# A change to a kernel

A Trainium2 kernel in raw Bass. Each change is traced through the code before it is run; then its result is given, and at the end why.

## The inputs

From the reference program:

~~~python
D_MODEL = 1024
BATCH = 1
SEQ = 1024
DEPTH = 1
DEC_BATCH = 1
DEC_SEQ = 256
PAST_LEN = 128
D_MIX = D_MODEL
HEAD_DIM = 64
D_ATTN = D_MIX // 2
N_HEADS = D_ATTN // HEAD_DIM
N_KV_HEADS = 2
Q_PER_KV = N_HEADS // N_KV_HEADS
D_KV = N_KV_HEADS * HEAD_DIM
D_CONV = D_MIX - D_ATTN
CONV_WIDTH = 31
CONV_PAD = CONV_WIDTH // 2
D_IN = D_ATTN + 2 * D_KV + 2 * D_CONV
N_EXPERTS = 16
CAPACITY_FACTOR = 2
D_EXPERT = D_MODEL
GRID_W = 64
ROPE_THETA = 10000.0
ROPE_AXIS_DIM = HEAD_DIM // 2
Q_BLOCK = 128
EPS = 1e-6
kernel_name = "hybrid_conformer_axialgqa_ec_moe_encoder"
_drawn_inputs = setup_inputs
def setup_inputs(seed: int = 0) -> dict:
    key = jax.random.key(seed)
    ks = jax.random.split(key, 24)
    f32 = jnp.float32
    nrm = lambda k, shape, sc: jax.random.normal(k, shape, f32) * sc
    D = D_MODEL
    return {
        "x_prompt": nrm(ks[0], (BATCH, SEQ, D), 1.0),
        "x_sample": nrm(ks[1], (DEC_BATCH, DEC_SEQ, D), 1.0),
        "c_prompt": nrm(ks[2], (BATCH, D), 1.0),
        "c_sample": nrm(ks[3], (DEC_BATCH, D), 1.0),
        "ada_w": nrm(ks[4], (DEPTH, D, 6 * D), 0.5 * D ** -0.5),
        "ada_b": nrm(ks[5], (DEPTH, 6 * D), 0.02),
        "norm_mix": 1.0 + nrm(ks[6], (DEPTH, D), 0.05),
        "w_in": nrm(ks[7], (DEPTH, D, D_IN), D ** -0.5),
        "q_norm": 1.0 + nrm(ks[8], (DEPTH, HEAD_DIM), 0.05),
        "k_norm": 1.0 + nrm(ks[9], (DEPTH, HEAD_DIM), 0.05),
        "conv_w": nrm(ks[10], (DEPTH, CONV_WIDTH, 1, D_CONV), CONV_WIDTH ** -0.5),
        "conv_b": nrm(ks[11], (DEPTH, D_CONV), 0.02),
        "conv_ln_g": 1.0 + nrm(ks[12], (DEPTH, D_CONV), 0.05),
        "conv_ln_b": nrm(ks[13], (DEPTH, D_CONV), 0.02),
        "w_out": nrm(ks[14], (DEPTH, D_MIX, D), D_MIX ** -0.5),
        "norm_ffn": 1.0 + nrm(ks[15], (DEPTH, D), 0.05),
        "w_router": nrm(ks[16], (DEPTH, D, N_EXPERTS), D ** -0.5),
        "w_gate": nrm(ks[17], (DEPTH, N_EXPERTS, D, D_EXPERT), D ** -0.5),
        "w_up": nrm(ks[18], (DEPTH, N_EXPERTS, D, D_EXPERT), D ** -0.5),
        "w_down": nrm(ks[19], (DEPTH, N_EXPERTS, D_EXPERT, D), D_EXPERT ** -0.5),
    }
def setup_inputs(seed=0):
    import zlib
    import numpy as np
    out = dict(_drawn_inputs(seed))
    spreads = {}
    factors = {'ada_b': 3.94,
     'norm_mix': 6.786,
     'q_norm': 8.0,
     'k_norm': 8.0,
     'conv_b': 8.0,
     'conv_ln_g': 7.046,
     'conv_ln_b': 8.0,
     'norm_ffn': 5.212}
    for name, (base, spread) in spreads.items():
        noise = np.random.default_rng([zlib.crc32(name.encode()), seed]).standard_normal(out[name].shape)
        drawn = base * np.exp(spread * noise) if base else spread * noise
        out[name] = __import__('jax').numpy.asarray(drawn.astype(out[name].dtype))
    for name, factor in factors.items():
        out[name] = (out[name] * factor).astype(out[name].dtype)
    return out
~~~

## The kernel

This version passes the check below. Parts that the changes do not touch are left out, as marked.

~~~python
from contextlib import ExitStack
import numpy as np
import concourse.bass as bass
from concourse import mybir
F32 = mybir.dt.float32
F32R = mybir.dt.float32r
U32 = mybir.dt.uint32
ACT = mybir.ActivationFunctionType
ALU = mybir.AluOpType
AX = mybir.AxisListType
P = 128
D = 1024
KC = D // P
SP_TOK, SS_TOK = 1024, 256
TOK = SP_TOK + SS_TOK
NT = TOK // P
NPAIR = NT // 2
HD = 64
NH = 8
NKV = 2
QPK = NH // NKV
DA = NH * HD
DKV = NKV * HD
DC = D - DA
CC = DC // P
TAPS = 31
PAD = TAPS // 2
D_IN = DA + 2 * DKV + 2 * DC
NQKV = DA + 2 * DKV
NE = 16
CAP_P = 2 * SP_TOK // NE
CAP_S = 2 * SS_TOK // NE
# ... lines 33 to 39 left out
C_SAMPLE = SP_TOK + 2 * PAD
C_LEN = C_SAMPLE + SS_TOK
# ... lines 42 to 49 left out
def encoder_layer(nc, x_p, x_s, c_p, c_s, ada_w, ada_b, norm_mix, w_in, q_norm, k_norm, conv_w, conv_b,
# ... lines 51 to 56 left out
    Z1 = small + 16384
    Z2 = Z1 + 81920
    Z3 = Z2 + 93184
    at = {"small": small}
    def put(name, shape, dt, offset):
        return nc.alloc_sbuf_tensor_at(name, shape, dt, offset=offset)
# ... lines 63 to 75 left out
    a2 = keep("a2", [P, KC, 2])
# ... lines 77 to 83 left out
    router = keep("router", [P, KC, NE])
# ... lines 85 to 102 left out
    gains = put("gains", [P, 2, HD], F32, Z3 + 2560)
    ngains = put("ngains", [P, 2, HD], F32, Z3 + 3072)
    cos_sb = put("cos_sb", [P, 8, HD // 2], F32, Z1 + 16384)
    sin_sb = put("sin_sb", [P, 8, HD // 2], F32, Z1 + 17408)
    q_st = put("q_st", [P, NT, NH, P], F32R, Z2)
    k_hi = put("k_hi", [P, NKV, TOK], F32R, Z2 + 40960)
    k_lo = put("k_lo", [P, NKV, TOK], F32R, Z2 + 51200)
    v_one = put("v_one", [P, NT, NKV, HD + 1], F32, Z2 + 61440)
    a_t = put("a_t", [P, CC, A_ROW], F32, Z2 + 71680)
    junk = put("junk", [P, D], F32, Z3 + 4096)
    qk = [put(f"qk{i}", [P, 10, HD], F32, Z3 + 8192 + 2560 * i) for i in range(2)]
    sq = put("sq", [P, 10, HD], F32, Z3 + 13312)
    rot1 = sq
    rot2 = put("rot2", [P, 10, HD], F32, Z3 + 15872)
    sig = put("sig", [P, 2, 2 * P], F32, Z3 + 18432)
    ada2 = [put(f"ada2_{i}", [P, KC, ADA_BLOCK], F32, o) for i, o in enumerate((Z1, Z1 + 32768, Z1 + 49152, Z1 + 65536))]
    diag = put("diag", [P, 2, 4, P], F32, Z1 + 32768)
    c_t = put("c_t", [P, CC, C_LEN], F32, Z3)
    w_out_sb = put("w_out_sb", [P, KC, D], F32, Z1)
    probs = put("probs", [P, 2, SP_TOK], F32, Z1 + 32768)
    probs_t = put("probs_t", [P, KC, QPK, P], F32, Z1 + 40960)
    mix_t = put("mix_t", [P, CC, TOK], F32, Z1 + 57344)
    q_now = put("q_now", [P, 2, P], F32R, Z1 + 77824)
    out_rows = put("out_rows", [P, QPK, HD], F32, Z1 + 78848)
    rsum = put("rsum", [P, QPK, 1], F32, Z1 + 79872)
    sq_c = [put(f"sq_c{i}", [P, CC, 512], F32, o) for i, o in enumerate((Z1 + 45056, Z1 + 32768))]
    rt_c = put("rt_c", [P, 512], F32, Z1 + 53248)
    rs_c = put("rs_c", [P, 512], F32, Z1 + 55296)
# ... lines 131 to 145 stand in the diff
    up_w_sb = put("up_w_sb", [P, NS, KC, MC], F32, Z2 + 32768)
    down_w_sb = put("down_w_sb", [P, NS, KC, MC], F32, Z1)
    xg_p = put("xg_p", [CAP_P, D], F32, Z1 + 32768)
    xg_s = put("xg_s", [CAP_S, D], F32, Z1 + 36864)
    ye_p = put("ye_p", [CAP_P, D], F32, Z1 + 40960)
    ye_s = put("ye_s", [CAP_S, D], F32, Z1 + 45056)
    xe_t = put("xe_t", [P, KC, CAP], F32, Z1 + 49152)
    hid = put("hid", [P, KC, CAP], F32, Z1 + 54272)
    y_t = put("y_t", [P, KC, CAP], F32, Z1 + 59392)
    sil = put("sil", [P, 2, CAP], F32, Z1 + 64512)
    with ExitStack() as ctx:
        two = [ctx.enter_context(nc.psum_tensor(f"banks{2 * i}", [P, 2, 512], F32)) for i in range(4)]
        def bank(k):
            return two[k // 2][:, k % 2, :]
        def sem(name):
            return ctx.enter_context(nc.semaphore(name))
# ... lines 162 to 167 left out
        w_out_loaded = sem("w_out_loaded")
# ... lines 169 to 205 left out
        conv_done = [sem(f"conv_done{c}") for c in range(CC)]
        q_copied = sem("q_copied")
# ... lines 208 to 216 left out
        out_copied = sem("out_copied")
        mean_ready = sem("mean_ready")
        centred = sem("centred")
        squared = sem("squared")
        var_ready = sem("var_ready")
        root_ready = sem("root_ready")
# ... lines 223 to 228 stand in the diff
        x1_ready = sem("x1_ready")
        x1_squared = sem("x1_squared")
        x1_root = sem("x1_root")
# ... lines 232 to 237 left out
        logits_ready = sem("logits_ready")
# ... lines 239 to 249 left out
        top_s_step = sem("top_s_step")
# ... lines 251 to 253 left out
        gate_w_loaded = [sem(f"gate_w_loaded{i}") for i in range(NS)]
        up_w_loaded = [sem(f"up_w_loaded{i}") for i in range(NS)]
        down_w_loaded = [sem(f"down_w_loaded{i}") for i in range(NS)]
# ... lines 257 to 286 left out
        def group(p):
            return 1 if p == NPAIR - 1 else 0
        def x_rows(p):
            src = x_s[0] if group(p) else x_p[0, 2 * P * p:2 * P * (p + 1), :]
            return src.rearrange("(a q) d -> q a d", q=P)
        def a_cols(p):
            return A_SAMPLE if group(p) else A_PROMPT + 2 * P * p
        def attention_phases():
            n = 0
            for t0, nt in ((0, SP_TOK // P), (SP_TOK // P, SS_TOK // P)):
                for j in range(NKV):
                    yield j, t0, nt, n
                    n += nt
        phases = list(attention_phases())
        STEPS = sum(ph[2] for ph in phases)
        HEADS_ALL = STEPS * QPK
        def steps_of(eng, nt, step):
            step(0, True, False)
            if nt > 2:
                with eng.Fori(1, nt - 1) as r:
                    step(r, False, False)
            step(nt - 1, False, True)
        def last_tile(i, l, first):
            j, t0, _, s0 = phases[i]
            if first:
                pj, pt0, pnt, _ = phases[i - 1]
                return s0 - 1, pt0 + pnt - 1, pj
            return l + (s0 - 1), l + (t0 - 1), j
# ... lines 315 to 320 stand in the diff
        @block.sync
        def _(sp):
            for r, src, n in ((ROW_C, c_p[0], KC), (ROW_C + KC, c_s[0], KC), (ROW_NMIX, norm_mix[0], KC),
                              (ROW_NFFN, norm_ffn[0], KC), (ROW_CB, conv_b[0], CC), (ROW_LG, ln_g[0], CC),
                              (ROW_LB, ln_b[0], CC), (ROW_AB, ada_b[0], 6 * KC)):
# ... lines 326 to 341 left out
            sp.dma_start(router[:, :, :], w_router[0].rearrange("(k q) e -> q k e", q=P)).then_inc(router_loaded, 16)
# ... lines 343 to 348 left out
            sp.wait_ge(qkv_ready, 2 * NT - 4)
            for b in range(ADA_FIRST, ADA_BLOCKS):
                i = b - ADA_FIRST
                if i == 1:
                    sp.wait_ge(qkv_ready, 2 * NT)
# ... lines 354 to 357 left out
            sp.dma_start(w_out_sb[:, :, :], w_out[0].rearrange("(k q) n -> q k n", q=P)).then_inc(w_out_loaded, 16)
            gate_view = w_gate[0].rearrange("e (k q) (s n) -> e s q k n", q=P, n=MC)
            up_view = w_up[0].rearrange("e (k q) (s n) -> e s q k n", q=P, n=MC)
            down_view = w_down[0].rearrange("e (k q) (s n) -> e s q k n", q=P, n=MC)
            for p in range(NPAIR):
                if p == 0:
                    sp.wait_ge(conv_out, 3 * CC)
                    sp.wait_ge(out_copied, STEPS + 1)
                else:
                    sp.wait_ge(x1_ready, 2 * p)
# ... lines 368 to 374 stand in the diff
                    dst_y = y_s[0] if group(p) else y_p[0, 2 * P * p:2 * P * (p + 1)]
                    dst_n = xn_s if group(p) else xn_p[2 * P * p:2 * P * (p + 1)]
                    sp.wait_ge(x1_ready, q + 1)
                    sp.dma_start(dst_y[P * a:P * (a + 1), :], x1[:, a, :]).then_inc(y_stored[a], 16)
# ... lines 379 to 384 stand in the diff
                for s in range(NS):
                    m = 2 * s + 1
                    sp.wait_ge(gate_ready, (e - 1) * KC + m + 1)
                    sp.dma_start(gate_w_sb[:, s], gate_view[e, s]).then_inc(gate_w_loaded[s], 16)
                    sp.wait_ge(up_ready, (e - 1) * KC + m + 1)
                    sp.dma_start(up_w_sb[:, s], up_view[e, s]).then_inc(up_w_loaded[s], 16)
                for s in range(NS):
# ... lines 392 to 395 left out
        def _(pool):
# ... lines 397 to 403 left out
            pool.memset(a_t[:, :, A_PROMPT + SP_TOK:A_SAMPLE], 0.0).then_inc(fills_made, 1)
            pool.memset(a_t[:, :, A_SAMPLE + SS_TOK:A_ROW], 0.0).then_inc(fills_made, 1)
            pool.memset(v_one[:, :, :, HD:HD + 1], 1.0).then_inc(fills_made, 1)
            for q in range(NT):
# ... lines 408 to 416 left out
                for b in range(2):
                    for g, h0, nh in ((0, 0, NH), (1, NH, NKV)):
# ... lines 419 to 423 left out
            pool.wait_ge(rows_ready, ADA_BLOCKS)
            def copy_q(n, h, t, head):
# ... lines 426 to 431 stand in the diff
            for i, (j, t0, nt, s0) in enumerate(phases):
                follow = (phases[i + 1][0], phases[i + 1][1]) if i + 1 < len(phases) else None
                def ahead(l, first, last):
                    n = (l + s0) * QPK
                    copy_q(n + 2, 2, l + t0, j * QPK + 2)
                    copy_q(n + 3, 3, l + t0, j * QPK + 3)
                    nxt = follow if last else (j, l + (t0 + 1))
                    if nxt is not None:
# ... lines 440 to 446 stand in the diff
                pool.wait_ge(mix_gated, q + 1)
                pool.tensor_tensor(x1[:, a, :], x1[:, a, :], x_again[:, a, :], ALU.add).then_inc(x1_ready, 1)
            def fetch(e, n):
                pool.tensor_copy(i_now[:, 0:1], i_top_p[:, bass.ds(e, 1)]).then_inc(idx_copied, 1)
                pool.tensor_copy(i_now[0:CAP_S, 1:2], i_top_s[0:CAP_S, bass.ds(e, 1)]).then_inc(idx_copied, 1)
# ... lines 452 to 454 left out
                pool.indirect_dma_start(xg_s[:, :], None, xn_s, bass.IndirectOffsetOnAxis(i_now[0:CAP_S, 1:2], axis=0)).then_inc(gathered, 16)
# ... lines 456 to 462 left out
            def expert(e, more):
# ... lines 464 to 467 left out
                pool.tensor_copy(i_now[0:CAP_S, 3:4], i_top_s[0:CAP_S, bass.ds(e, 1)]).then_inc(idx_copied, 1)
# ... lines 469 to 473 left out
                pool.indirect_dma_start(y_s[0], bass.IndirectOffsetOnAxis(i_now[0:CAP_S, 3:4], axis=0), ye_s[:, :], None,
# ... lines 475 to 481 left out
        def _(act):
            act.wait_ge(cols_ready, 1)
            act.activation(silu_c[:, :], cols[:, ROW_C:ROW_C + 2 * KC], ACT.Silu).then_inc(silu_ready, 1)
            def copy_rows(b):
# ... lines 486 to 488 left out
                act.activation(mod_rows[:, b % 2, :], bank(2 + b % 2)[0:2, :], ACT.Copy).then_inc(rows_copied, 1)
            for b in range(ADA_FIRST):
                copy_rows(b)
            def square_x(p):
# ... lines 493 to 500 left out
                act.activation(rt_x[:, :], ss_x[:, :], ACT.Sqrt, scale=1.0 / D, bias=eps_col[:, :]).then_inc(x_root, 1)
# ... lines 502 to 522 left out
            def copies(p, a):
# ... lines 524 to 528 left out
                act.activation(qk[a][:, 0:NH, :], bank(4 + a).rearrange("p (h d) -> p h d", h=NH), ACT.Copy).then_inc(qkv_copied, 1)
                act.wait_ge(qkv_ready, 2 * q + 2)
                act.activation(qk[a][:, NH:NH + NKV, :], bank(6 + a)[:, 0:DKV].rearrange("p (h d) -> p h d", h=NKV), ACT.Copy)
                act.activation(v_one[:, q, :, 0:HD], bank(6 + a)[:, DKV:2 * DKV].rearrange("p (h d) -> p h d", h=NKV),
                               ACT.Copy).then_inc(qkv_copied, 1)
# ... lines 534 to 573 left out
            for n in range(4):
                act.wait_ge(gate_rows_ready, n + 1)
                act.activation(gate1_row[:, n // 2, 512 * (n % 2):512 * (n % 2) + 512], bank(2 + n % 2), ACT.Copy).then_inc(gate_rows_copied, 1)
            act.sem_inc(turn_bank_free, 2)
            def exponent(n, h, nk):
                act.wait_ge(max_ready, n + 1)
                act.activation(probs[:, h % 2, 0:P * nk], two[h % 2][:, :, :].rearrange("p b n -> p (b n)")[:, 0:P * nk], ACT.Exp,
                               bias=negmax[:, h:h + 1]).then_inc(probs_ready, 1)
            def probs_out(n, h, nk):
                act.wait_ge(weighed, n + 1)
                for half in range(2):
                    act.wait_ge(turned, 2 * n + half + 1)
                    kk = nk // 2
                    act.activation(probs_t[:, kk * half:kk * half + kk, h, :],
                                   bank(4 + half)[:, 0:kk * P].rearrange("p (k q) -> p k q", k=kk), ACT.Copy).then_inc(turn_bank_free, 1)
            def mix_out(step, t, j):
                act.wait_ge(out_turned, step + 1)
                act.sem_inc(act_steps, 1)
                act.activation(mix_t[:, 2 * j:2 * j + 2, bass.ds(t * P, P)], bank(7)[:, 0:2 * P].rearrange("p (c q) -> p c q", c=2),
                               ACT.Copy).then_inc(out_copied, 1)
            def squares(s):
# ... lines 595 to 597 left out
                for c in range(CC):
                    act.wait_ge(centred, CC * s + c + 1)
                    act.activation(sq_c[s % 2][:, c, 0:n], c_t[:, c, o:o + n], ACT.Square).then_inc(squared, 1)
            def root(s):
                n = SPANS[s][1]
                act.wait_ge(var_ready, s + 1)
# ... lines 604 to 609 stand in the diff
                    n = (l + s0) * QPK
                    nxt_nk = nt if not last else phases[i + 1][2] if i + 1 < len(phases) else None
                    for h in range(QPK):
                        if h + 1 < QPK:
                            exponent(n + h + 1, h + 1, nt)
                        elif nxt_nk is not None:
                            exponent(n + QPK, 0, nxt_nk)
                        probs_out(n + h, h, nt)
                        if h == 2 and not (first and i == 0):
                            mix_out(*last_tile(i, l, first))
                if t0 == 0:
# ... lines 621 to 627 stand in the diff
            mix_out(*last_tile(len(phases) - 1, phases[-1][2], False))
            squares(1)
            squares(2)
            root(1)
            root(2)
            for s, (o, n) in enumerate(SPANS):
                for c in range(CC):
# ... lines 635 to 640 stand in the diff
                if q >= 2:
                    act.wait_ge(xn_stored[a], 16 * (q // 2))
                    act.wait_ge(t2_ready[1], 2 * ((q - 2) // 2) + 2)
                if q:
                    act.wait_ge(x1_recip, q)
                act.activation(xn2[:, a, :], x1[:, a, :], ACT.Square, accum_out=ss_x[:, 0:1]).then_inc(x1_squared, 1)
# ... lines 647 to 668 stand in the diff
                act.activation(aff[:, t0:t1, :], aff[:, t0:t1, :], ACT.Exp).then_inc(router_exp, 1)
            exp_logits(0, 0, SP_TOK // P)
            norm2(2 * NPAIR - 2)
# ... lines 672 to 674 left out
            exp_logits(1, SP_TOK // P, NT)
            def y_out(e, half):
                act.wait_ge(y_turned, 2 * e + half + 1)
                act.sem_inc(act_steps, 1)
                act.activation(ye_p[:, 512 * half:512 * half + 512], bank(6), ACT.Copy,
                               scale=g_top_p[:, bass.ds(e, 1)]).then_inc(ye_ready, 1)
                act.activation(ye_s[:, 512 * half:512 * half + 512], bank(7)[0:CAP_S, :], ACT.Copy,
                               scale=g_top_s[0:CAP_S, bass.ds(e, 1)]).then_inc(ye_ready, 1)
            act.wait_ge(top_ready, 4)
            act.sem_inc(ye_ready, 1)
            with act.Fori(0, NE) as e:
# ... lines 686 to 692 left out
        def _(pe):
# ... lines 694 to 799 left out
            pe.wait_ge(u_gated, CC * NPAIR)
# ... lines 801 to 804 left out
            pe.wait_ge(qkv_copied, 2 * NT)
# ... lines 806 to 821 left out
            def scores(n, h, j, t0, nk, first=False):
                pe.wait_ge(q_copied, n + 1)
# ... lines 824 to 832 left out
            def turn_probs(n, h, nk):
                pe.wait_ge(probs_ready, n + 1)
                kk = nk // 2
                for half in range(2):
                    pe.wait_ge(turn_bank_free, 2 * n + half + 1)
# ... lines 838 to 849 left out
            def turn_out(step):
                pe.wait_ge(out_divided, step + 2)
                pe.wait_ge(out_copied, step + 1)
# ... lines 853 to 856 left out
            def mean(s):
                o, n = SPANS[s]
                if s:
                    pe.wait_ge(centred, CC * s)
# ... lines 861 to 864 left out
            def variance(s):
                n = SPANS[s][1]
                pe.wait_ge(squared, CC * (s + 1))
# ... lines 868 to 870 left out
            pe.sem_inc(weighed, QPK)
            pe.sem_inc(out_divided, 1)
            pe.sem_inc(out_copied, 1)
# ... lines 874 to 876 left out
            for i, (j, t0, nt, s0) in enumerate(phases):
                def attend(l, first, last):
                    step = l + s0
                    n = step * QPK
                    ahead = (j, t0, nt) if not last else phases[i + 1][0:3] if i + 1 < len(phases) else None
                    behind = (j, t0, nt) if not first else phases[i - 1][0:3] if i else None
                    for h in range(QPK):
                        turn_probs(n + h, h, nt)
                        if h < 2:
                            scores(n + h + 2, h + 2, j, t0, nt)
                        elif ahead is not None:
                            scores(n + h + 2, h - 2, *ahead)
                        if h:
                            weigh(n + h - 1, step, h - 1, j, t0, nt)
                        elif behind is not None:
                            weigh(n - 1, step, QPK - 1, *behind)
                        if h == 2 and behind is not None:
                            turn_out(l + (s0 - 1))
                if t0 == 0:
                    steps_of(pe, nt, attend)
# ... lines 897 to 905 left out
            weigh(HEADS_ALL - 1, STEPS - 1, QPK - 1, *phases[-1][0:3])
            pe.wait_ge(probs_ready, HEADS_ALL)
            mean(2)
            turn_out(STEPS - 1)
            variance(1)
            variance(2)
# ... lines 912 to 923 stand in the diff
                pe.wait_ge(xn2_ready, 2 * p + 2)
                for i in range(4):
# ... lines 926 to 933 left out
            def route(p):
                for b in range(2):
                    pe.wait_ge(t2_free[b], 2 * p + 2)
# ... lines 937 to 945 stand in the diff
            for p in range(NPAIR - 1):
                project_out(2 * p, 0)
                project_out(2 * p, 1)
                if p:
                    turn_x1(p - 1)
                project_out(2 * p + 1, 0)
                project_out(2 * p + 1, 1)
                if p:
                    route(p - 1)
            def turn_logits(p0, p1):
                pe.wait_ge(logits_copied, p1)
                for t in range(2 * p0, 2 * p1):
                    last = pe.transpose(bank(7)[:, NE * t:NE * (t + 1)], logits_t[:, P * t:P * (t + 1)], ident[0:NE, 0:NE])
# ... lines 959 to 973 stand in the diff
            turn_logits(NPAIR - 1, NPAIR)
            pe.wait_ge(aff_ready, 2)
            for t in range(SP_TOK // P, NT):
                o = 256 + P * (t - SP_TOK // P)
                last = pe.transpose(bank(7)[0:NE, o:o + P], aff[:, t, :], ident[:, :])
            last.then_inc(aff_turned, 1)
            pe.wait_ge(mix_gated, NT)
            pe.wait_ge(top_float, 4)
            for i in range(2):
                pe.transpose(bank(0)[:, NE * i:NE * (i + 1)], top_p[:, i, :], ident[0:NE, 0:NE])
            for i in range(2):
                last = pe.transpose(bank(0)[0:CAP_S, NE * (2 + i):NE * (3 + i)], top_s[:, i, :], ident[0:NE, 0:NE])
            last.then_inc(top_turned, 1)
            def turn_token(e, k):
                pe.transpose(bank(k % 2)[:, 0:CAP_P], xg_p[:, P * k:P * (k + 1)], ident[:, :])
                pe.transpose(bank(k % 2)[:, CAP_P:CAP], xg_s[:, P * k:P * (k + 1)], ident[0:CAP_S, 0:CAP_S]).then_inc(x_turned, 1)
            def turn_y(e, m):
# ... lines 991 to 994 left out
                pe.transpose(bank(6)[:, o:o + P], y_t[:, m, 0:CAP_P], ident[:, :])
                last = pe.transpose(bank(7)[0:CAP_S, o:o + P], y_t[:, m, CAP_P:CAP], ident[:, :])
# ... lines 997 to 1005 left out
            def expert(e, more):
                pe.wait_ge(x_scaled, KC * e + KC)
                for m in range(KC):
                    pe.wait_ge(hid_ready, KC * e + m + 1)
                    if m % 2 == 0:
                        pe.wait_ge(gate_w_loaded[m // 2], 16 * e + 16)
                    columns(m % 2, gate_w_sb, m, xe_t, None, 0).then_inc(gate_ready, 1)
# ... lines 1013 to 1039 left out
        def _(dve):
            dve.wait_ge(cols_turned, 1)
            dve.tensor_copy(cols[:, :], bank(0)[:, 0:ROWS]).then_inc(cols_ready, 1)
            dve.tensor_copy(taps[:, :, :], bank(0)[:, 128:128 + CC * TAPS].rearrange("p (c t) -> p c t", c=CC)).then_inc(cols_ready, 1)
# ... lines 1044 to 1150 left out
            dve.wait_ge(u_gated, CC * NPAIR)
            dve.wait_ge(fills_made, 6)
            def tap(c, k, n):
                dve.wait_ge(conv_done[c], n)
                dve.scalar_tensor_tensor(out=c_t[:, c, :], in0=a_t[:, c, bass.ds(k, C_LEN)], scalar=taps[:, c, bass.ds(k, 1)],
                                         in1=c_t[:, c, :], op0=ALU.mult, op1=ALU.add).then_inc(conv_done[c], 1)
            dve.wait_ge(rotated, NT)
# ... lines 1158 to 1179 left out
            def divide(step):
                dve.wait_ge(weighed, step * QPK + 2 * QPK)
# ... lines 1182 to 1184 left out
                dve.tensor_tensor(out_rows[:, :, :], o[:, :, 0:HD], rsum[:, :, :].to_broadcast([P, QPK, HD]), ALU.mult).then_inc(out_divided, 1)
            def centre(s):
                o, n = SPANS[s]
                dve.wait_ge(mean_ready, s + 1)
                for c in range(CC):
                    dve.wait_ge(conv_done[c], TAPS)
                    dve.scalar_tensor_tensor(out=c_t[:, c, o:o + n], in0=bank(MEAN_BANK[s])[:, 0:n], scalar=-1.0 / DC,
                                             in1=c_t[:, c, o:o + n], op0=ALU.mult, op1=ALU.add).then_inc(centred, 1)
# ... lines 1193 to 1224 left out
            divide(STEPS - 1)
            centre(2)
            for s in range(len(SPANS)):
# ... lines 1228 to 1230 left out
                if s:
                    dve.wait_ge(scaled, CC * s)
                dve.reciprocal(rs_c[:, 0:n], rt_c[:, 0:n]).then_inc(inv_ready, 1)
                dve.wait_ge(inv_ready, s + 1)
                dve.wait_ge(squared, CC * (s + 1))
                for c in range(CC):
                    dve.tensor_tensor(c_t[:, c, o:o + n], c_t[:, c, o:o + n], rs_c[:, 0:n], ALU.mult).then_inc(scaled, 1)
            def gate_mix(q):
                a = q % 2
                dve.wait_ge(mix_ready, q + 1)
                if q >= 2:
                    dve.wait_ge(y_stored[a], 16 * (q // 2))
                    dve.wait_ge(xn2_ready, q - 1)
                g = group(q // 2)
                dve.tensor_tensor(x1[:, a, :], two[a][:, :, :].rearrange("p b n -> p (b n)"), gate1_row[:, g, :], ALU.mult).then_inc(mix_gated, 1)
            def norm_x1(q):
                a = q % 2
                dve.wait_ge(x1_root, q + 1)
                dve.reciprocal(rs_x[:, 0:1], rt_x[:, 0:1]).then_inc(x1_recip, 1)
                dve.wait_ge(x1_recip, q + 1)
# ... lines 1251 to 1275 stand in the diff
                dve.wait_ge(logits_turned, g + 1)
                lg = bank(7)[:, NE * t0:NE * t1].rearrange("p (t e) -> p t e", e=NE)
                dve.tensor_reduce(smx[:, 0, t0:t1], lg, AX.X, ALU.max).then_inc(router_max, 1)
                dve.wait_ge(router_max, g + 1)
                dve.tensor_tensor(aff[:, t0:t1, :], lg, smx[:, 0, t0:t1].unsqueeze(2).to_broadcast([P, t1 - t0, NE]),
                                  ALU.subtract).then_inc(router_shifted, 1)
            def affinities(g, t0, t1):
                dve.wait_ge(router_exp, g + 1)
                dve.tensor_reduce(smx[:, 1, t0:t1], aff[:, t0:t1, :], AX.X, ALU.add).then_inc(router_sum, 1)
                dve.wait_ge(router_sum, g + 1)
                dve.reciprocal(smx[:, 2, t0:t1], smx[:, 1, t0:t1]).then_inc(router_inv, 1)
                dve.wait_ge(router_inv, g + 1)
                dve.tensor_tensor(aff[:, t0:t1, :], aff[:, t0:t1, :], smx[:, 2, t0:t1].unsqueeze(2).to_broadcast([P, t1 - t0, NE]),
                                  ALU.mult).then_inc(aff_ready, 1)
            def top_eight(vals, top, idx, r, step):
                if r:
                    dve.wait_ge(step, 3 * r)
                dve.max(top[:, 0, 8 * r:8 * r + 8], vals[:, :]).then_inc(step, 1)
                dve.wait_ge(step, 3 * r + 1)
                dve.max_index(idx[:, 8 * r:8 * r + 8], top[:, 0, 8 * r:8 * r + 8], vals[:, :]).then_inc(step, 1)
# ... lines 1296 to 1326 stand in the diff
            dve.tensor_copy(top_s[:, 1, :], idx_s[:, :]).then_inc(top_float, 2)
            dve.wait_ge(top_turned, 1)
            dve.tensor_copy(g_top_p[:, 0:NE], bank(0)[:, 0:NE]).then_inc(top_ready, 1)
            dve.tensor_copy(i_top_p[:, 0:NE], bank(0)[:, NE:2 * NE]).then_inc(top_ready, 1)
            dve.tensor_copy(g_top_s[0:CAP_S, 0:NE], bank(0)[0:CAP_S, 2 * NE:3 * NE]).then_inc(top_ready, 1)
            dve.tensor_copy(i_top_s[0:CAP_S, 0:NE], bank(0)[0:CAP_S, 3 * NE:4 * NE]).then_inc(top_ready, 1)
            def token_out(e, k):
                dve.wait_ge(x_turned, KC * e + k + 1)
                b = bank(k % 2)
                dve.tensor_scalar(xe_t[:, k, 0:CAP_P], b[:, 0:CAP_P], a2[:, k, 0:1], mod[:, SHIFT2 + k, 0:1], ALU.mult, ALU.add)
                dve.tensor_scalar(xe_t[:, k, CAP_P:CAP], b[:, CAP_P:CAP], a2[:, k, 1:2], mod[:, SHIFT2 + k, 1:2],
                                  ALU.mult, ALU.add).then_inc(x_scaled, 1)
            def expert(e, more):
# ... lines 1340 to 1343 left out
                for m in range(KC):
                    dve.wait_ge(down_ready, KC * e + m + 1)
                    b = bank(4 + m % 2)
                    dve.tensor_scalar(y_t[:, m, 0:CAP_P], b[:, 0:CAP_P], mod[:, GATE2 + m, 0:1], None, ALU.mult)
                    dve.tensor_scalar(y_t[:, m, CAP_P:CAP], b[:, CAP_P:CAP], mod[:, GATE2 + m, 1:2], None, ALU.mult).then_inc(y_scaled, 1)
# ... lines 1349 to 1381 left out
~~~

## The check

Each version is built for the chip and then run in the instruction-level simulator with its race detector on. The run must end, and the outputs must be finite and agree with the reference within bounds. A version can fail by a data race, a semaphore race, a deadlock, NaN or inf, wrong values, a read of memory that it has not written, or a refusal by the build. The simulator fills memory that was never written with NaN and refuses most reads of bytes that still belong to an earlier tile.

## Change 1, to the kernel above

~~~diff
--- before.py
+++ after.py
@@ -131,15 +131,20 @@
     x_again = put("x_again", [P, 2, D], F32, Z1 + 32768)
     x1 = put("x1", [P, 2, D], F32, Z1 + 40960)
     xn2 = put("xn2", [P, 2, D], F32, Z1 + 49152)
-    h2_t = put("h2_t", [P, 2, KC, 2 * P], F32, Z2 + 65536)
+    h2_t = put("h2_t", [P, KC, 2 * P], F32, Z2 + 65536)
+    w_hi = put("w_hi", [P, KC, D], F32R, Z2)
+    w_lo = put("w_lo", [P, KC, D], F32R, Z1)
+    s_hi = put("s_hi", [P, 2, KC, P], F32R, Z2 + 73728)
+    mix_lo = put("mix_lo", [P, CC, TOK], F32R, Z1 + 57344)
+    c_lo = put("c_lo", [P, CC, C_LEN], F32R, Z3)
     logits_t = put("logits_t", [NE, TOK], F32, Z2 + 81920)
-    aff = put("aff", [P, NT, NE], F32, Z3)
-    aff_p = put("aff_p", [NE, SP_TOK], F32, Z3 + 1024)
-    aff_s = put("aff_s", [NE, SS_TOK], F32, Z3 + 5120)
-    top_p = put("top_p", [NE, 2, CAP_P], F32, Z3 + 6144)
-    top_s = put("top_s", [NE, 2, CAP_S], F32, Z3 + 7168)
-    idx_p = put("idx_p", [NE, CAP_P], U32, Z3 + 7680)
-    idx_s = put("idx_s", [NE, CAP_S], U32, Z3 + 8192)
+    aff = put("aff", [P, NT, NE], F32, Z2 + 87040)
+    aff_p = put("aff_p", [NE, SP_TOK], F32, Z1 + 77824)
+    aff_s = put("aff_s", [NE, SS_TOK], F32, Z2 + 88064)
+    top_p = put("top_p", [NE, 2, CAP_P], F32, Z2 + 89088)
+    top_s = put("top_s", [NE, 2, CAP_S], F32, Z2 + 90112)
+    idx_p = put("idx_p", [NE, CAP_P], U32, Z2 + 90624)
+    idx_s = put("idx_s", [NE, CAP_S], U32, Z2 + 91136)
     MC = 256
     NS = D // MC
     gate_w_sb = put("gate_w_sb", [P, NS, KC, MC], F32, Z2)
@@ -223,6 +228,10 @@
         inv_ready = sem("inv_ready")
         scaled = sem("scaled")
         conv_out = sem("conv_out")
+        w_hi_ready = sem("w_hi_ready")
+        w_lo_ready = sem("w_lo_ready")
+        s_hi_ready = sem("s_hi_ready")
+        s_lo_ready = sem("s_lo_ready")
         x_reloaded = sem("x_reloaded")
         mix_ready = sem("mix_ready")
         mix_gated = sem("mix_gated")
@@ -315,6 +324,9 @@
         SPANS = ((0, 512), (512, 512), (C_SAMPLE, SS_TOK))
         MEAN_BANK = (1, 1, 0)
         VAR_BANK = (3, 1, 2)
+        def tile_parts(t_mix, t_c, q):
+            o = C_SAMPLE + P * (q % 2) if group(q // 2) else P * q
+            return t_mix[:, :, P * q:P * (q + 1)], t_c[:, :, o:o + P]
         def conv_slices(c, k):
             return a_t[:, c, k:k + C_LEN]
         block = ctx.enter_context(nc.Block())
@@ -368,7 +380,6 @@
                 sp.dma_start(x_again[:, :, :], x_rows(p)).then_inc(x_reloaded, 16)
                 if p == 0:
                     for s in range(NS):
-                        sp.dma_start(gate_w_sb[:, s], gate_view[0, s]).then_inc(gate_w_loaded[s], 16)
                         sp.dma_start(up_w_sb[:, s], up_view[0, s]).then_inc(up_w_loaded[s], 16)
                 for a in range(2):
                     q = 2 * p + a
@@ -379,6 +390,8 @@
                     sp.wait_ge(xn2_ready, q + 1)
                     sp.dma_start(dst_n[P * a:P * (a + 1), :], xn2[:, a, :]).then_inc(xn_stored[a], 16)
             sp.wait_ge(mix_ready, NT)
+            for s in range(NS):
+                sp.dma_start(gate_w_sb[:, s], gate_view[0, s]).then_inc(gate_w_loaded[s], 16)
             for s in range(NS):
                 sp.dma_start(down_w_sb[:, s], down_view[0, s]).then_inc(down_w_loaded[s], 16)
             with sp.Fori(1, NE) as e:
@@ -426,6 +439,9 @@
                 if n is not None:
                     pool.wait_ge(scores_ready, n - 1)
                 pool.tensor_copy(q_now[:, h % 2, :], q_st[:, t, head, :]).then_inc(q_copied, 1)
+            def low_weights(k):
+                pool.wait_ge(w_hi_ready, k + 1)
+                pool.tensor_tensor(w_lo[:, k, :], w_out_sb[:, k, :], w_hi[:, k, :].bitcast(F32), ALU.subtract).then_inc(w_lo_ready, 1)
             j0, t0, _, _ = phases[0]
             copy_q(None, 0, t0, j0 * QPK)
             copy_q(None, 1, t0, j0 * QPK + 1)
@@ -440,7 +456,13 @@
                         nj, tile = nxt
                         copy_q(n + 4, 0, tile, nj * QPK)
                         copy_q(n + 5, 1, tile, nj * QPK + 1)
-                steps_of(pool, nt, ahead)
+                if t0 == 0:
+                    steps_of(pool, nt, ahead)
+                else:
+                    for l in range(2):
+                        ahead(l, l == 0, l == 1)
+                        low_weights(2 * (2 * j + l))
+                        low_weights(2 * (2 * j + l) + 1)
             for q in range(NT):
                 p, a = q // 2, q % 2
                 pool.wait_ge(x_reloaded, 16 * (p + 1))
@@ -604,6 +626,10 @@
                 if s:
                     act.wait_ge(inv_ready, s)
                 act.activation(rt_c[:, 0:n], bank(VAR_BANK[s])[:, 0:n], ACT.Sqrt, scale=1.0 / DC, bias=eps_col[:, :]).then_inc(root_ready, 1)
+            def high_weights(k):
+                act.wait_ge(w_out_loaded, 16)
+                act.wait_ge(q_copied, SP_TOK // P * NKV * QPK)
+                act.activation(w_hi[:, k, :], w_out_sb[:, k, :], ACT.Copy).then_inc(w_hi_ready, 1)
             exponent(0, 0, phases[0][2])
             for i, (j, t0, nt, s0) in enumerate(phases):
                 def soft(l, first, last):
@@ -621,7 +647,11 @@
                     steps_of(act, nt, soft)
                 else:
                     soft(0, True, False)
+                    high_weights(4 * j)
+                    high_weights(4 * j + 1)
                     soft(1, False, True)
+                    high_weights(4 * j + 2)
+                    high_weights(4 * j + 3)
                     if j == 0:
                         squares(0)
             root(0)
@@ -635,6 +665,16 @@
                     act.wait_ge(scaled, CC * s + c + 1)
                     act.activation(c_t[:, c, o:o + n], c_t[:, c, o:o + n], ACT.Silu, scale=cols[:, ROW_LG + c:ROW_LG + c + 1],
                                    bias=cols[:, ROW_LB + c:ROW_LB + c + 1]).then_inc(conv_out, 1)
+            def tile_high(q):
+                if q >= 2:
+                    act.wait_ge(mix_ready, q - 1)
+                act.wait_ge(out_copied, STEPS + 1)
+                act.wait_ge(conv_out, CC * (q // 4 + 1))
+                attn, conv = tile_parts(mix_t, c_t, q)
+                act.activation(s_hi[:, q % 2, 0:CC, :], attn, ACT.Copy)
+                act.activation(s_hi[:, q % 2, CC:KC, :], conv, ACT.Copy).then_inc(s_hi_ready, 1)
+            tile_high(0)
+            tile_high(1)
             def norm2(q):
                 a = q % 2
                 act.wait_ge(x1_ready, q + 1)
@@ -647,22 +687,28 @@
                 act.wait_ge(x1_squared, q + 1)
                 act.activation(rt_x[:, 0:1], ss_x[:, 0:1], ACT.Sqrt, scale=1.0 / D, bias=eps_col[:, :]).then_inc(x1_root, 1)
             def h2_out(p):
+                if p:
+                    act.wait_ge(logits_ready, p)
                 for i in range(0, 4, 2):
                     n = 4 * p + i
                     act.wait_ge(t2_ready[n % 2], n // 2 + 1)
                     for c in range(2):
                         k = 2 * i + c
-                        last = act.activation(h2_t[:, p % 2, k, :], bank(4 + n % 2)[:, 256 * c:256 * (c + 1)], ACT.Identity,
+                        last = act.activation(h2_t[:, k, :], bank(4 + n % 2)[:, 256 * c:256 * (c + 1)], ACT.Identity,
                                               scale=a2[:, k, group(p):group(p) + 1],
                                               bias=mod[:, SHIFT2 + k, group(p):group(p) + 1])
                     last.then_inc(t2_free[n % 2], 1)
             def logits_out(p):
                 act.wait_ge(logits_ready, p + 1)
                 act.activation(logits_t[:, 2 * P * p:2 * P * (p + 1)], bank(6)[0:NE, 0:2 * P], ACT.Copy).then_inc(logits_copied, 1)
+            tile_high(2)
             for p in range(NPAIR - 1):
                 norm2(2 * p)
+                tile_high(2 * p + 3)
                 norm2(2 * p + 1)
                 h2_out(p)
+                if p < NPAIR - 2:
+                    tile_high(2 * p + 4)
                 logits_out(p)
             def exp_logits(g, t0, t1):
                 act.wait_ge(router_shifted, g + 1)
@@ -912,12 +958,14 @@
             def project_out(q, half):
                 if q >= 2:
                     pe.wait_ge(mix_gated, q - 1)
-                o = C_SAMPLE + P * (q % 2) if group(q // 2) else P * q
-                pe.wait_ge(conv_out, CC * (q // 4 + 1))
+                attn, conv = tile_parts(mix_lo, c_lo, q)
+                pe.wait_ge(s_lo_ready, q + 1)
                 for k in range(KC):
-                    lhs = mix_t[:, k, P * q:P * (q + 1)] if k < CC else c_t[:, k - CC, o:o + P]
-                    last = pe.matmul(two[q % 2][:, half, :], lhs, w_out_sb[:, k, 512 * half:512 * half + 512],
-                                     start=(k == 0), stop=(k == KC - 1))
+                    high = s_hi[:, q % 2, k, :]
+                    low = attn[:, k, :] if k < CC else conv[:, k - CC, :]
+                    for i, (s, w) in enumerate(((high, w_hi), (high, w_lo), (low, w_hi))):
+                        last = pe.matmul(two[q % 2][:, half, :], s, w[:, k, 512 * half:512 * half + 512],
+                                         start=(k == 0 and i == 0), stop=(k == KC - 1 and i == 2))
                 if half == 1:
                     last.then_inc(mix_ready, 1)
             def turn_x1(p):
@@ -937,9 +985,9 @@
                 if p:
                     pe.wait_ge(logits_copied, p)
                 for k in range(KC):
-                    last = pe.matmul(bank(6)[0:NE, 0:2 * P], router[:, k, :], h2_t[:, p % 2, k, :], start=(k == 0), stop=(k == KC - 1))
+                    last = pe.matmul(bank(6)[0:NE, 0:2 * P], router[:, k, :], h2_t[:, k, :], start=(k == 0), stop=(k == KC - 1))
                 last.then_inc(logits_ready, 1)
-            pe.wait_ge(w_out_loaded, 16)
+            pe.wait_ge(w_lo_ready, KC)
             pe.wait_ge(root_ready, 3)
             pe.wait_ge(out_copied, STEPS + 1)
             pe.wait_ge(router_loaded, 16)
@@ -959,15 +1007,15 @@
                 last.then_inc(logits_turned, 1)
             project_out(2 * NPAIR - 2, 0)
             turn_x1(NPAIR - 2)
-            project_out(2 * NPAIR - 2, 1)
             route(NPAIR - 2)
-            project_out(2 * NPAIR - 1, 0)
             turn_logits(0, NPAIR - 1)
-            project_out(2 * NPAIR - 1, 1)
             pe.wait_ge(aff_ready, 1)
             for t in range(SP_TOK // P):
                 last = pe.transpose(bank(4 + t // 4)[0:NE, P * (t % 4):P * (t % 4) + P], aff[:, t, :], ident[:, :])
             last.then_inc(aff_turned, 1)
+            project_out(2 * NPAIR - 2, 1)
+            project_out(2 * NPAIR - 1, 0)
+            project_out(2 * NPAIR - 1, 1)
             pe.wait_ge(aff_copied, 2)
             turn_x1(NPAIR - 1)
             route(NPAIR - 1)
@@ -1251,25 +1299,39 @@
                 dve.tensor_scalar(xn2[:, a, :], x1[:, a, :], rs_x[:, 0:1], None, ALU.mult).then_inc(xn2_ready, 1)
             def h2_out(p):
                 g = group(p)
+                if p:
+                    dve.wait_ge(logits_ready, p)
                 for i in range(1, 4, 2):
                     n = 4 * p + i
                     dve.wait_ge(t2_ready[n % 2], n // 2 + 1)
                     for c in range(2):
                         k = 2 * i + c
-                        last = dve.tensor_scalar(h2_t[:, p % 2, k, :], bank(4 + n % 2)[:, 256 * c:256 * (c + 1)], a2[:, k, g:g + 1],
+                        last = dve.tensor_scalar(h2_t[:, k, :], bank(4 + n % 2)[:, 256 * c:256 * (c + 1)], a2[:, k, g:g + 1],
                                                  mod[:, SHIFT2 + k, g:g + 1], ALU.mult, ALU.add)
                     last.then_inc(t2_free[n % 2], 1)
+            def tile_low(q):
+                dve.wait_ge(s_hi_ready, q + 1)
+                attn, conv = tile_parts(mix_t, c_t, q)
+                attn_lo, conv_lo = tile_parts(mix_lo, c_lo, q)
+                dve.tensor_tensor(attn_lo, attn, s_hi[:, q % 2, 0:CC, :].bitcast(F32), ALU.subtract)
+                dve.tensor_tensor(conv_lo, conv, s_hi[:, q % 2, CC:KC, :].bitcast(F32), ALU.subtract).then_inc(s_lo_ready, 1)
+            tile_low(0)
+            tile_low(1)
             dve.wait_ge(gate_rows_copied, 4)
             dve.wait_ge(scale_ready, 2)
             gate_mix(0)
+            tile_low(2)
             norm_x1(0)
             gate_mix(1)
+            tile_low(3)
             norm_x1(1)
             for p in range(1, NPAIR - 1):
                 gate_mix(2 * p)
                 h2_out(p - 1)
+                tile_low(2 * p + 2)
                 norm_x1(2 * p)
                 gate_mix(2 * p + 1)
+                tile_low(2 * p + 3)
                 norm_x1(2 * p + 1)
             h2_out(NPAIR - 2)
             def shift_logits(g, t0, t1):
@@ -1296,31 +1358,37 @@
                 dve.wait_ge(step, 3 * r + 2)
                 dve.match_replace(vals[:, :], top[:, 0, 8 * r:8 * r + 8], vals[:, :], LOWEST).then_inc(step, 1)
             TP = SP_TOK // P
-            gate_mix(2 * NPAIR - 2)
             shift_logits(0, 0, TP)
             affinities(0, 0, TP)
-            norm_x1(2 * NPAIR - 2)
             dve.wait_ge(aff_turned, 1)
             for i in range(2):
                 dve.tensor_copy(aff_p[:, 512 * i:512 * i + 512], bank(4 + i)[0:NE, :]).then_inc(aff_copied, 1)
             dve.wait_ge(aff_copied, 2)
-            gate_mix(2 * NPAIR - 1)
             for r in range(CAP_P // 8):
                 top_eight(aff_p, top_p, idx_p, r, top_p_step)
                 if r == 1:
+                    gate_mix(2 * NPAIR - 2)
+                if r == 3:
+                    norm_x1(2 * NPAIR - 2)
+                if r == 5:
+                    gate_mix(2 * NPAIR - 1)
+                if r == 7:
                     norm_x1(2 * NPAIR - 1)
-                if r == 3:
+                if r == 9:
                     h2_out(NPAIR - 1)
-                if r == 5:
+                if r == 11:
                     shift_logits(1, TP, NT)
-                if r == 6:
+                if r == 12:
                     affinities(1, TP, NT)
-                if r == 7:
+                if r == 13:
                     dve.wait_ge(aff_turned, 2)
                     dve.tensor_copy(aff_s[:, :], bank(7)[0:NE, 256:256 + SS_TOK]).then_inc(aff_copied, 1)
                     dve.wait_ge(aff_copied, 3)
-                if r >= CAP_P // 8 - CAP_S // 8:
-                    top_eight(aff_s, top_s, idx_s, r - (CAP_P // 8 - CAP_S // 8), top_s_step)
+                    top_eight(aff_s, top_s, idx_s, 0, top_s_step)
+                if r == 14:
+                    top_eight(aff_s, top_s, idx_s, 1, top_s_step)
+            for r in range(2, CAP_S // 8):
+                top_eight(aff_s, top_s, idx_s, r, top_s_step)
             dve.wait_ge(top_p_step, 3 * CAP_P // 8)
             dve.wait_ge(top_s_step, 3 * CAP_S // 8)
             dve.tensor_copy(top_p[:, 1, :], idx_p[:, :]).then_inc(top_float, 2)
~~~

### Trace

1. The diff, in order.
 - Layout: `h2_t` drops to one slot. `w_hi` sits at Z2, `w_lo` over `w_out_sb`, `s_hi` at Z2+73728, `mix_lo` over `mix_t`, `c_lo` over `c_t`. The router buffers leave Z3.
 - Four semaphores and `tile_parts` are added.
 - SP: the first gate load moves behind `mix_ready` NT.
 - Pool: `low_weights` joins the sample phases.
 - ACT: `high_weights`, `tile_high`, and a `logits_ready` wait in `h2_out`.
 - PE: three F32R products per k; the tail is reordered.
 - DVE: `tile_low`, the same `h2_out` wait, and a rescheduled top-k loop.

2. Bytes in Z2.
 - `w_hi` takes 8·1024·4 = 32768, so 0..32768. `up_w_sb` is 32768..65536.
 - `h2_t` takes 8·256·4 = 8192, to 73728. `s_hi` takes 2·8·128·4 = 8192, to 81920.
 - `logits_t` ends at 87040 and `aff` at 87680. `aff_s` is 88064..89088, `top_p` ends at 90112, `top_s` at 90368, `idx_p` at 91136, `idx_s` at 91264.
 - Z2 spans 93184, so nothing collides among the new buffers.
 - `aff_p` is Z1+77824..81920, above `mix_t`'s end at 77824.
 - The expert buffers end near Z1+65792 and miss it.

3. Does `w_hi` destroy live queries? `q_st` has 4096 bytes per tile, so `w_hi[:, k]` lies on tile k, k = 0..7, all prompt tiles. The phases are (0,0,8,0), (1,0,8,8), (0,8,2,16), (1,8,2,18), so the first 64 copies are the prompt's. ACT waits `q_copied` for 8·2·4 = 64. Tiles 8 and 9 lie at 32768..40960, untouched. Closed by `act.wait_ge(q_copied, SP_TOK // P * NKV * QPK)`.

4. Weight split. ACT waits `w_out_loaded`, copies k and increments `w_hi_ready`. Pool waits k+1 and then writes `w_lo[:, k]` over the same bytes it reads, element on element. ACT's read of row k is complete by that wait. Index order: Pool does 0,1 / 2,3 / 4,5 / 6,7, and ACT does 4j, 4j+1, then 4j+2, 4j+3, the same order. Both engines touch SBUF only, so Pool's bar from PSUM does not matter here.

5. Can Pool and ACT block each other? Take phase 2, l=0, n=64. Pool copies indices 66..69 before it waits for `w_hi_ready` 1. ACT must first finish `soft(0)`, whose farthest need is `exponent(68)`, hence scores 68 and `q_copied` 69. PE's step 16 issues scores 66..69 and needs `q_copied` 70, which is already supplied. ACT then makes rows 0 and 1 and Pool goes on. At l=1 Pool copies up to 73 before waiting; ACT needs index 72. In phase 3, l=1 (n=76), `nxt` is None and only 78 and 79 are copied, the last heads. No cycle.

6. `s_hi` covers bytes of `a_t` (from Z2+71680). Are taps still reading? `tile_high(0)` follows the Silu loop, whose waits on `scaled` follow `centre` for every c, which waits `conv_done[c]` for TAPS. Closed. `mix_t` is complete at `out_copied` 21 (20 mixes plus PE's one). `c_t` is ordered by `conv_out`: tiles 0..3 need 4, tiles 4..7 need 8, tiles 8 and 9 need 12. A same-engine read after write thus has its semaphore wait, as the Trainium skill's VectorE page asks for by its measurements.

7. In-place low parts. DVE waits `s_hi_ready` q+1 and then overwrites tile q's columns. ACT's reads of that tile precede the increment; later `tile_high` calls read other columns. Sample columns are 1054 + 128·(q%2), the last ending at 1310 = `C_LEN`. PE waits `s_lo_ready` q+1. Slot reuse: `tile_high(q)` waits `mix_ready` q-1, meaning `project_out(q-2)` is complete, and that itself followed `tile_low(q-2)`. Both readers are covered.

8. Steady-state order, first trip.
 - PE projects 0 and 1.
 - ACT `tile_high(2)` needs `mix_ready` 1. DVE does `gate_mix(0)`, `tile_low(2)`, `norm_x1(0)`; the last needs `norm2(0)`, which sits right after `tile_high(2)`.
 - ACT `tile_high(3)` needs `mix_ready` 2. DVE `gate_mix(1)` and `tile_low(3)` follow, then `norm2(1)`.
 - PE `project_out(2)` needs `s_lo_ready` 3 and `mix_gated` 1, both met.

9. Middle and last trips. At p=2 ACT runs `tile_high(7)`, `norm2(5)`, `h2_out(2)`, then `tile_high(8)` waiting `mix_ready` 7. PE `project_out(6)` needs `s_lo_ready` 7 and `mix_gated` 5, both from DVE's trip 2. `turn_x1(2)` follows it and feeds `h2_out(2)`. At p=3 `tile_high(9)` waits `mix_ready` 8; `project_out(7)` needs only `s_lo_ready` 8 and `mix_gated` 6. DVE `tile_low(9)` waits `s_hi_ready` 10, placed before `norm2(7)`. Tiles 0..9 are each made once, since p=3 skips `tile_high(10)`.

10. Single `h2_t`: both writers wait `logits_ready` p, which is `route(p-1)` complete. In DVE's trip p, `h2_out(p-1)` needs `route(p-2)`, issued at the end of PE's trip p-1. No cycle, and the overwrite is guarded.

11. PE tail.
 - `project_out(8,0)` needs `mix_gated` 7 and `s_lo_ready` 9. `turn_x1(3)` and `route(3)` follow; `turn_logits(0,4)` then needs `logits_copied` 4, which ACT gives before `exp_logits(0)`.
 - DVE reaches `shift_logits(0)` without `gate_mix(8)`, so `aff_ready` 1 does not depend on the delayed half. The `aff` transposes use banks 4 and 5, freed by `t2_free` in `route(3)`.
 - The remaining halves go to banks 1, 2, 3. Each half has its own bank and its own `start` at k=0, i=0, so splitting tile 8 does not clear its sum.

12. DVE top loop. At r=1 `gate_mix(8)` needs `mix_ready` 9, which PE gives without top-k results. r=3 needs `norm2(8)`; r=5 `gate_mix(9)`; r=7 `norm_x1(9)`. Lines 672 to 674 of ACT are left out; the unseen lines did the second norm, and the forecast rests on the printed order around them. r=9 consumes `turn_x1(4)`, r=11 `logits_turned` 2, r=12 `router_exp` 2, r=13 `aff_turned` 2. Sample rounds are 0 at r=13, 1 at r=14, then 2 and 3: four rounds, `top_s_step` 12. The prompt reaches 48. Both final waits are met.

13. Moved gate load: `w_hi` is read by PE until tile 9. SP waits `mix_ready` 10 and then loads gate and down, so neither weight half is overwritten early. `gate_w_loaded` still reaches 16 for e=0. The up load starts at 32768 and misses `w_hi`. It overlaps `q_st` tiles 8, 9, the keys and part of `v_one`, finished at `out_copied` 21.

14. Numbers and legality: every matmul operand is F32R, written as F32R by ACT, Pool or DVE; subtractions read the high part through `bitcast(F32)`. high·high + high·low + low·high drops only low·low. That should stay close to fp32, though expert choice by `dve.max` is sensitive to near-ties. The Trainium skill does not say what width F32R keeps. The semaphore total cannot be formed; growth is four.

15. Weighing. No unordered access, cycle or wrong count was found. The riskiest new access is ACT writing `w_hi` over `q_st` while attention runs, closed by the `q_copied` wait for 64. Second is the in-place `mix_lo`/`c_lo` write, closed by `s_hi_ready`. The residual risk is the split's precision in expert selection and the left-out lines. The forecast is a pass.

Verdict before the run: it passes the check (chance of passing: 84 in 100).

### Result

The version passed the check.

## Why change 1 passed

A near version read memory that it had not written, or went out of bounds:

~~~text
RuntimeError: Attempt to read data for sbuf tensor c_t_104 (id: 61) accessed memory that's potentially conflicting with
  - aff_p_122 (line 62, 
~~~

From that version to this one (the hunks that bear on the fault; 15 others are left out):

~~~diff
--- before.py
+++ after.py
@@ -132,13 +132,18 @@
     x1 = put("x1", [P, 2, D], F32, Z1 + 40960)
     xn2 = put("xn2", [P, 2, D], F32, Z1 + 49152)
-    h2_t = put("h2_t", [P, 2, KC, 2 * P], F32, Z2 + 65536)
+    h2_t = put("h2_t", [P, KC, 2 * P], F32, Z2 + 65536)
+    w_hi = put("w_hi", [P, KC, D], F32R, Z2)
+    w_lo = put("w_lo", [P, KC, D], F32R, Z1)
+    s_hi = put("s_hi", [P, 2, KC, P], F32R, Z2 + 73728)
+    mix_lo = put("mix_lo", [P, CC, TOK], F32R, Z1 + 57344)
+    c_lo = put("c_lo", [P, CC, C_LEN], F32R, Z3)
     logits_t = put("logits_t", [NE, TOK], F32, Z2 + 81920)
-    aff = put("aff", [P, NT, NE], F32, Z3)
-    aff_p = put("aff_p", [NE, SP_TOK], F32, Z3 + 1024)
-    aff_s = put("aff_s", [NE, SS_TOK], F32, Z3 + 5120)
-    top_p = put("top_p", [NE, 2, CAP_P], F32, Z3 + 6144)
-    top_s = put("top_s", [NE, 2, CAP_S], F32, Z3 + 7168)
-    idx_p = put("idx_p", [NE, CAP_P], U32, Z3 + 7680)
-    idx_s = put("idx_s", [NE, CAP_S], U32, Z3 + 8192)
+    aff = put("aff", [P, NT, NE], F32, Z2 + 87040)
+    aff_p = put("aff_p", [NE, SP_TOK], F32, Z1 + 77824)
+    aff_s = put("aff_s", [NE, SS_TOK], F32, Z2 + 88064)
+    top_p = put("top_p", [NE, 2, CAP_P], F32, Z2 + 89088)
+    top_s = put("top_s", [NE, 2, CAP_S], F32, Z2 + 90112)
+    idx_p = put("idx_p", [NE, CAP_P], U32, Z2 + 90624)
+    idx_s = put("idx_s", [NE, CAP_S], U32, Z2 + 91136)
     MC = 256
     NS = D // MC
@@ -913,10 +959,12 @@
                 if q >= 2:
                     pe.wait_ge(mix_gated, q - 1)
-                o = C_SAMPLE + P * (q % 2) if group(q // 2) else P * q
-                pe.wait_ge(conv_out, CC * (q // 4 + 1))
+                attn, conv = tile_parts(mix_lo, c_lo, q)
+                pe.wait_ge(s_lo_ready, q + 1)
                 for k in range(KC):
-                    lhs = mix_t[:, k, P * q:P * (q + 1)] if k < CC else c_t[:, k - CC, o:o + P]
-                    last = pe.matmul(two[q % 2][:, half, :], lhs, w_out_sb[:, k, 512 * half:512 * half + 512],
-                                     start=(k == 0), stop=(k == KC - 1))
+                    high = s_hi[:, q % 2, k, :]
+                    low = attn[:, k, :] if k < CC else conv[:, k - CC, :]
+                    for i, (s, w) in enumerate(((high, w_hi), (high, w_lo), (low, w_hi))):
+                        last = pe.matmul(two[q % 2][:, half, :], s, w[:, k, 512 * half:512 * half + 512],
+                                         start=(k == 0 and i == 0), stop=(k == KC - 1 and i == 2))
                 if half == 1:
                     last.then_inc(mix_ready, 1)
~~~

The easiest place to break is the reordered tail. PE now issues `project_out(2 * NPAIR - 2, 1)` and both halves of tile 9 after the `aff` transposes. DVE meanwhile copies banks 4 and 5 into `aff_p`, needing only `aff_turned` 1.

The near version's tail is not among the printed hunks; the message fits this same order. It has `aff_p` at Z3 + 1024..5120, inside `c_t`. Sample columns of chunk 0 start at 1054, byte 4216: tile 8 is 4216..4728 and tile 9 is 4728..5240. With that order the second half of tile 8 and both halves of tile 9 could still be unread when `aff_p` was written. The message names a read of `c_t` against `aff_p`; the reader is likely `project_out` on tile 8 or 9.

Here `aff_p = put(..., Z1 + 77824)` keeps it right. The bytes end at 81920, start where `mix_t` ends, and lie on `q_now`, `out_rows` and `rsum`, whose use is over once `out_copied` reaches 21. `c_lo` is thus intact for the late products.

In the kernel before the change, the old address was safe because PE issued `project_out(2 * NPAIR - 1, 1)` before those transposes, and the Trainium skill says matmuls complete in program order. The rule comes from the code's addresses and the message: the bytes of an aliased buffer may be written only when ordered after the old buffer's last read of those same bytes before it rewrites them, or by the instruction that makes that read, element on element. The simulator pass settles nothing about the chip.

The trace in hindsight. The forecast was right. Steps 2 and 11 together decide it: `aff_p` sits above `mix_t`, and the late halves have their own banks. But step 2 compared `aff_p` only with `mix_t` and the expert buffers, not with `q_now`, `out_rows` and `rsum`, and no step asked why `aff_p` had to leave Z3 + 1024..5120 once PE's late halves moved behind the transposes; step 15 ranked other accesses as riskiest. Step 12 rests on ACT lines left out. The result settles step 14's doubt on split precision and expert choice for the tested inputs, and on the semaphore total for the build.

To carry over. When a reordering lets a matmul on an old buffer run after work that fills aliased scratch buffers, compute the byte ranges of the reads still to come and compare them with each scratch buffer written in between.
